# A change to a kernel

A Trainium2 kernel in Tile for eight cores. Each change is traced through the code before it is run; then its result is given, and at the end why.

## The inputs

From the reference program:

~~~python
D_MODEL = 1024
BATCH = 1
SEQ = 256
DEPTH = 2
GRID_W = 64
CTX_LEN = 256
EPS = 1e-6
ROPE_THETA = 10000.0
Q_BLOCK = 128
N_MOD = 6
CHUNK = 128
A_GROUPS = 4
A_WIDTH = 512
A_HEAD = A_WIDTH // A_GROUPS
B_WIDTH = 512
POOL_WINDOWS = (2, 4, 8, 16)
B_GROUP = B_WIDTH // len(POOL_WINDOWS)
AB_IN = 2 * A_WIDTH + B_WIDTH
AB_OUT = A_WIDTH + B_WIDTH
HEAD_DIM = 64
C_HEADS = 8
C_KV_HEADS = 2
C_Q = C_HEADS * HEAD_DIM
C_KV = C_KV_HEADS * HEAD_DIM
D_HEADS = 8
D_NOPE = 64
D_ROPE = 32
D_V = 64
Q_RANK = 384
KV_RANK = 256
OFF_KC = C_Q
OFF_VC = OFF_KC + C_KV
OFF_CQ = OFF_VC + C_KV
OFF_CKV = OFF_CQ + Q_RANK
OFF_KR = OFF_CKV + KV_RANK
CD_IN = OFF_KR + D_ROPE
CD_OUT = C_HEADS * HEAD_DIM + D_HEADS * D_V
D_FF = 2816
N_EXPERTS = 8
TOP_K = 2
D_FF_EXPERT = 2816
kernel_name = "hybrid_diffusion_prefix_trunk"
_drawn_inputs = setup_float32
def setup_float32(seed: int = 0) -> dict:
    key = jax.random.key(0)
    ks = iter(jax.random.split(key, 32))
    n_even = (DEPTH + 1) // 2
    n_odd = DEPTH // 2
    D = D_MODEL
    def nrm(shape, scale):
        return scale * jax.random.normal(next(ks), shape, jnp.float32)
    def gain(shape):
        return 1.0 + 0.1 * jax.random.normal(next(ks), shape, jnp.float32)
    return {
        "x": nrm((BATCH, SEQ, D), 1.0),
        "c": nrm((BATCH, D), 1.0),
        "ctx": nrm((BATCH, CTX_LEN, D), 1.0),
        "c_ctx": nrm((D,), 1.0),
        "ada_w": nrm((DEPTH, D, N_MOD * D), D ** -0.5),
        "ada_b": nrm((DEPTH, N_MOD * D), 0.02),
        "ab_w_in": nrm((n_even, D, AB_IN), D ** -0.5),
        "a_v_gain": gain((n_even, A_WIDTH)),
        "a_w_s": nrm((n_even, A_GROUPS, CHUNK, CHUNK), CHUNK ** -0.5),
        "a_b_s": gain((n_even, A_GROUPS, CHUNK)),
        "b_w_pool": nrm((n_even, len(POOL_WINDOWS), B_GROUP, B_GROUP), B_GROUP ** -0.5),
        "b_scale": gain((n_even, B_WIDTH)),
        "ab_w_out": nrm((n_even, AB_OUT, D), AB_OUT ** -0.5),
        "ffn_w_gate": nrm((n_even, D, D_FF), D ** -0.5),
        "ffn_w_up": nrm((n_even, D, D_FF), D ** -0.5),
        "ffn_w_down": nrm((n_even, D_FF, D), D_FF ** -0.5),
        "cd_w_in": nrm((n_odd, D, CD_IN), D ** -0.5),
        "c_q_gain": gain((n_odd, HEAD_DIM)),
        "c_k_gain": gain((n_odd, HEAD_DIM)),
        "d_cq_gain": gain((n_odd, Q_RANK)),
        "d_ckv_gain": gain((n_odd, KV_RANK)),
        "d_w_uq": nrm((n_odd, Q_RANK, D_HEADS * (D_NOPE + D_ROPE)), Q_RANK ** -0.5),
        "d_w_ukv": nrm((n_odd, KV_RANK, D_HEADS * (D_NOPE + D_V)), KV_RANK ** -0.5),
        "cd_w_out": nrm((n_odd, CD_OUT, D), CD_OUT ** -0.5),
        "moe_router": nrm((n_odd, D, N_EXPERTS), D ** -0.5),
        "moe_w_gate": nrm((n_odd, N_EXPERTS, D, D_FF_EXPERT), D ** -0.5),
        "moe_w_up": nrm((n_odd, N_EXPERTS, D, D_FF_EXPERT), D ** -0.5),
        "moe_w_down": nrm((n_odd, N_EXPERTS, D_FF_EXPERT, D), D_FF_EXPERT ** -0.5),
        "final_gain": gain((D,)),
    }
def setup_float32(seed=0):
    import zlib
    import numpy as np
    out = dict(_drawn_inputs(seed))
    spreads = {}
    factors = {'c_q_gain': 8.0, 'c_k_gain': 7.016, 'd_cq_gain': 3.794}
    for name, (base, spread) in spreads.items():
        noise = np.random.default_rng([zlib.crc32(name.encode()), seed]).standard_normal(out[name].shape)
        drawn = base * np.exp(spread * noise) if base else spread * noise
        out[name] = __import__('jax').numpy.asarray(drawn.astype(out[name].dtype))
    for name, factor in factors.items():
        out[name] = (out[name] * factor).astype(out[name].dtype)
    return out
def setup_inputs():
    return {k: jnp.asarray(v).astype(jnp.bfloat16) for k, v in setup_float32(0).items()}
~~~

## The kernel

This version passes the check below. Parts that the changes do not touch are left out, as marked.

~~~python
import numpy as np
import concourse.bass as bass
from concourse import mybir
BF = mybir.dt.bfloat16
F32 = mybir.dt.float32
H = mybir.dt.float16
I32 = mybir.dt.int32
ACT = mybir.ActivationFunctionType
OP = mybir.AluOpType
AX = mybir.AxisListType
G = [list(range(8))]
A8 = ("core_a", "core_b", "hbm")
EPS = 1e-6
NE = 8
FS = 352
MT = [(0, 128), (128, 128), (256, 96)]
MX = [0, 128, 224]
def input_shard_spec():
    return {
        "ada_w": (None, None, A8),
        "ada_b": (None, A8),
        "a_w_s": (None, None, ("core_b", "hbm"), None),
        "a_b_s": (None, None, ("core_b", "hbm")),
        "ffn_w_gate": (None, None, A8),
        "ffn_w_up": (None, None, A8),
        "ffn_w_down": (None, A8, None),
        "moe_w_gate": (None, None, None, A8),
        "moe_w_up": (None, None, None, A8),
        "moe_w_down": (None, None, A8, None),
    }
def _pool_table():
    t = np.zeros((8, 96, 4, 64), np.float32)
    for r in range(8):
        s = min(max(32 * r - 8, 0), 208)
        for g, w in enumerate((2, 4, 8, 16)):
            for i in range(32):
                pos = 32 * r + i
                lo = min(max(pos - w // 2, 0), 256)
                hi = min(max(pos - w // 2 + w, 0), 256)
                for q in range(lo, hi):
                    for v in range(2):
                        t[r, 48 * v + q - s, g, 32 * v + i] += 1.0 / (hi - lo)
                for v in range(2):
                    t[r, 48 * v + pos - s, g, 32 * v + i] -= 1.0
    return t
def _rope(rot):
    ax = rot // 2
    t = np.arange(256)
    inv = 10000.0 ** (-np.arange(0, ax, 2, dtype=np.float32) / ax)
    ang = np.concatenate([(t // 64)[:, None] * inv, (t % 64)[:, None] * inv], -1).astype(np.float32)
    return np.cos(ang), np.sin(ang)
def _rope_table():
    out = np.zeros((8, 64, 192), np.float32)
    cc, sc = _rope(64)
    cd, sd = _rope(32)
    for r in range(8):
        sl = slice(32 * r, 32 * r + 32)
        out[r, :32, 0:64] = np.concatenate([cc[sl], cc[sl]], 1)
        out[r, :32, 64:128] = np.concatenate([-sc[sl], sc[sl]], 1)
        out[r, :32, 128:160] = np.concatenate([cd[sl], cd[sl]], 1)
        out[r, :32, 160:192] = np.concatenate([-sd[sl], sd[sl]], 1)
        out[r, 32:, 0:64] = 1.0
        out[r, 32:, 128:160] = 1.0
    return out
def kernel(tc, ins, outs):
    nc = tc.nc
    V, S, T, P = nc.vector, nc.scalar, nc.tensor, nc.gpsimd
# ... lines 68 to 72 left out
    def sbpool(name, **kw):
        p = tc.sbuf_pool(name=name, bufs=1, **kw)
        es.append(p)
        return p.__enter__()
    wp = sbpool("wts")
    pers = sbpool("pers")
    cur = [pers]
    def phase(name):
        if cur[0] is not pers:
            es.pop().__exit__(None, None, None)
        cur[0] = sbpool(name, reuse_waits="tile") if name else pers
    psp = tc.psum_pool(name="ps", bufs=8)
    pp = psp.__enter__()
    def bank(dt=F32):
        return pp.tile([128, 512 if dt == F32 else 1024], dt, name="bank", tag="bank")
    PERS = set("cm zero iota1 iotaf eps dum xc s16a s16b vrow rtb gqk rtr ident triu onesD ones1 ct cth sil silf vec mine0 mine1 mt0 mt1 mods0 mods1 "
               "sc1_0 sc2_0 sc1_1 sc2_1 xT tmp sq hN rb h2 h1 rtf hb hm lg top nv0 ex".split())
    nrs = [0]
    def table(f, src=None):
        return S.activation(dum[:], eps[0:1, 0:1] if src is None else src, f, bias=eps[0:1, 0:1], scale=0.0)
    def rsq(dst, src, after=None):
        nrs[0] += 1
        t = at(list(dst.shape), F32, f"rsq{nrs[0]}")
        i = S.activation(t[:], src, ACT.Sqrt, bias=eps[0:dst.shape[0], 0:1])
        if after is not None:
            tc.add_manual_dep(i.ins, after.ins.name, NOSYNC, reason="table order")
        V.reciprocal(dst, t[:])
    def wt(shape, off, name, dt=BF):
        return wp.tile(shape, dt, name=name, tag=name, offset=off)
    def at(shape, dt, name, **kw):
        return (pers if name in PERS else cur[0]).tile(shape, dt, name=name, tag=name, **kw)
# ... lines 104 to 111 left out
    NOSYNC = mybir.DependencyInfo(mybir.DependencyClass.NoSync, mybir.DependencyReason.DATA)
    SYNC = mybir.DependencyInfo(mybir.DependencyClass.Sync, mybir.DependencyReason.DATA)
    gate = [None]
    depth = [2]
    def ldw(out, in_):
        i = ld(out=out, in_=in_)
        if gate[0] is not None:
            tc.add_manual_dep(i.ins, gate[0].ins.name, SYNC, reason="bulk load behind the exchange")
        if len(bulk) >= depth[0]:
            tc.add_manual_dep(i.ins, bulk[-depth[0]].ins.name, SYNC, reason="bulk load depth")
        bulk.append(i)
    def lds(out, in_):
        i = ld(out=out, in_=in_)
        tc.add_manual_dep(i.ins, bulk[-1].ins.name, NOSYNC, reason="small load behind the bulk load")
    xd, cd_ = ins["x"], ins["ctx"]
    vrow = at([96, 128], BF, "vrow")
    def lds2(out, in_):
        lds(out, in_)
    la = nc.scalar.dma_start
    GU = 11328
    DN = 6144
    w_ada0 = wt([128, 8, 768], 40960, "w_ada0")
    w_in = [wt([128, 8, 512], 8192 * i, f"w_in{i}") for i in range(3)]
    w_out = wt([128, 8, 1024], 24576, "w_out")
    w_fg = wt([128, 8, FS], 5 * GU, "w_fg")
    w_fu = wt([128, 8, FS], 5 * GU + 5632, "w_fu")
    w_fd = wt([128, 3, 1024], 6 * GU, "w_fd")
    w_ada1 = wt([128, 8, 768], 6 * GU + DN, "w_ada1")
# ... lines 140 to 143 left out
    def kp(src):
        return src.rearrange("(k p) n -> p k n", p=128)
    ada = ins["ada_w"]
    cm = at([128, 256], H, "cm")
# ... lines 148 to 150 left out
    def rows(p):
        return nc.s_assert_within(32 * p - 8 + 8 * ((7 - p) // 7) - 8 * (p // 7), 0, 208), nc.s_assert_within(128 * (p // 4), 0, 128)
    def own(p):
        return nc.s_assert_within(8 - 8 * ((7 - p) // 7) + 8 * (p // 7), 0, 16)
    def vload(a, b, src, q=nc.sync.dma_start):
        q(out=vrow[a:b, :], in_=src.rearrange("(k p) -> k p", p=128))
# ... lines 157 to 161 left out
    ld(out=cm[:], in_=c_mat[:])
    ldw(out=w_ada0[:, 0:4, :], in_=kp(ada[0, 0:512, :]))
    gpid = nc.gpsimd.partition_id()
    chunks = ((ld, pid, xd, tx), (nc.gpsimd.dma_start, gpid, cd_, tcx))
    for q, p, src, tt in chunks:
        q(out=tt[:], in_=src[0, bass.ds(rows(p)[1], 128), :])
    ldw(out=w_ada0[:, 4:8, :], in_=kp(ada[0, 512:1024, :]))
    for v, (q, p, src, tt) in enumerate(chunks):
        q(out=th[48 * v:48 * v + 48, :], in_=src[0, bass.ds(rows(p)[0], 48), :])
    win = ins["ab_w_in"]
    def ld_in(i):
        for h in range(2):
            ldw(out=w_in[i][:, 4 * h:4 * h + 4, :], in_=kp(win[0, 512 * h:512 * h + 512, 512 * i:512 * i + 512]))
    w_gu = [wt([128, 16 * FS], e * GU, f"w_gu{e}") for e in range(NE)]
    w_dn = [wt([128, 3, 1024], 8 * GU + e * DN, f"w_dn{e}") for e in range(NE)]
    def ld_down(dst, src):
        ldw(out=dst[:, 0:2, :], in_=src[0:256, :].rearrange("(m p) n -> p m n", p=128))
        ldw(out=dst[0:96, 2, :], in_=src[256:352, :])
    def ld_gu(es_, parts=(0, 1)):
        for e in es_:
            for a in parts:
                nm = ("moe_w_gate", "moe_w_up")[a]
                ldw(out=w_gu[e][:, 8 * FS * a:8 * FS * a + 8 * FS].rearrange("p (k n) -> p k n", k=8), in_=kp(ins[nm][0, e]))
    ld_in(1)
    idh = cm[:, 0:128]
# ... lines 187 to 195 left out
    iota1 = at([128, 256], BF, "iota1")
    P.iota(iota1[:], [[1, 256]], base=1, channel_multiplier=0, allow_small_or_imprecise_dtypes=True)
    iotaf = at([128, 512], H, "iotaf")
    P.iota(iotaf[:], [[1, 512]], base=1, channel_multiplier=0, allow_small_or_imprecise_dtypes=True)
    vt_ps = bank(BF)
    T.transpose(vt_ps[:, 0:16], vrow[0:16, :], ident[0:16, 0:16])
# ... lines 202 to 219 left out
    def warm(n, after, bk_=None):
        ps = bank() if bk_ is None else bk_
        for i in range(n):
            m_ = T.matmul(ps[:], zero[:], iotaf[:], start=True, stop=True)
            tc.add_manual_dep(m_.ins, after.ins.name, SYNC, reason="clock keep-alive")
    mis = []
    def ada_mods(l, w):
        ps = bank()
        pv = ps[:, 0:24].rearrange("p (i v) -> p i v", v=4)
        T.matmul(ps[:, 0:24], zero[:], iotaf[:, 0:24], start=True, stop=False, skip_group_check=True)
        for k in range(8):
            for i in range(6):
                T.matmul(pv[:, i, :], w[:, k, 128 * i:128 * i + 128], sil[:, k, :], start=False, stop=(k == 7), skip_group_check=True)
        m = at([128, 6, 2], F32, f"mine{l}")
        t = at([128, 6, 2], F32, f"mt{l}")
        vb = vec[:, 16 + 6 * l:22 + 6 * l].unsqueeze(2).to_broadcast([128, 6, 2])
        V.tensor_add(t[:], pv[:, :, 2:4], vb)
        mi = V.tensor_add(m[:], pv[:, :, 0:2], t[:])
        mis.append(mi)
        every = at([128, 8, 12], F32, f"mods{l}")
        gather(every[:], m[:].rearrange("p i v -> p (i v)"), "R p f -> S p R f", src=mi)
        M = every[:].rearrange("p r (i v) -> p (r i) v", v=2)
# ... lines 242 to 244 left out
        V.tensor_scalar_add(sc2[:], M[:, 32:40, :], 1.0)
        return dict(sh1=M[:, 0:8, :], sc1=sc1, g1=M[:, 16:24, :], sh2=M[:, 24:32, :], sc2=sc2, g2=M[:, 40:48, :])
    def xchg(out, in_, src=None, **kw):
        with tc.collective(replica_groups=G, shared_outs=[out], sems=1) as cc:
            (recv,) = cc.sems
            inc = cc.remote_dma_broadcast_einops(out, in_, remote_sem=recv, **kw)
            gate[0] = src or cc.last_trigger
            cc.wait_inc(recv, inc, acquire=[out])
    def xchg2(outs_, ins_, src=None, **kw):
        with tc.collective(replica_groups=G, shared_outs=[o[:] for o in outs_], sems=2) as cc:
            incs = [cc.remote_dma_broadcast_einops(o[:], i, remote_sem=r, **kw) for o, i, r in zip(outs_, ins_, cc.sems)]
            gate[0] = src or cc.last_trigger
            for o, r, n in zip(outs_, cc.sems, incs):
                cc.wait_inc(r, n, acquire=[o[:]])
    def gather(out, in_, pat, src=None, **kw):
        xchg(out, in_, src, repeat=pat, **kw)
    def a2a(out, in_, src=None, pat="R p S f -> S p R f"):
        xchg(out, in_, src, rearrange=pat)
# ... lines 263 to 266 left out
    def msq(i):
        t, n = tiles[i]
        return S.activation(junk[0:n, :], t[0:n, :], ACT.Square, scale=1.0 / 32, accum_out=ms[0:n, i:i + 1])
    msq(0)
    msq(1)
# ... lines 272 to 280 left out
    pt = at([96, 4, 64], H, "pt")
    lds(pt[:], c_pool[bass.ds(pid, 1), :, :, :].rearrange("a p g t -> (a p) g t"))
    bsb = at([128, 4, 32], BF, "bsb")
    lds(bsb[:], ins["a_b_s"][0:1].flatten().partition_broadcast(128).rearrange("a (g p) -> a g p", g=4))
# ... lines 285 to 287 left out
    for h in range(2):
        ldw(out=w_out[:, 4 * h:4 * h + 4, :], in_=kp(wo[0, 512 * h:512 * h + 512, :]))
    ldw(out=w_fg[:], in_=kp(ins["ffn_w_gate"][0]))
    ldw(out=w_fu[:], in_=kp(ins["ffn_w_up"][0]))
    ld_down(w_fd, ins["ffn_w_down"][0])
    V.tensor_copy(triu[:], cm[:, 128:256])
    hCH = [at([128, 8, 128], H, "hC0"), at([128, 8, 128], H, "hC1"), at([128, 8, 96], H, "hH")]
    def token_t(i):
# ... lines 296 to 298 left out
        tc.add_manual_dep(ti.ins, mis[0].ins.name, NOSYNC, reason="modulation vectors first")
# ... lines 300 to 303 left out
        if i:
            S.copy(out=hCH[i][:], in_=pv[:, :, 0:n])
        else:
            V.tensor_copy(hCH[i][:], pv[:, :, 0:n])
    token_t(0)
# ... lines 309 to 318 left out
    V.tensor_copy(xT[:].rearrange("p k (v t) -> p k v t", v=2),
                  pv[:, :, 0:96].rearrange("p k (v t) -> p k v t", v=2)[:, :, :, bass.ds(own(nc.vector.partition_id()), 32)])
    hH = hCH[2][:].rearrange("p k (v t) -> p k v t", v=2)
    def mod1(ap, k, v, eng):
        sc, sh = m0["sc1"][:, k, v:v + 1], m0["sh1"][:, k, v:v + 1]
        if eng == 2:
            P.tensor_scalar(ap, ap, sc, sh, OP.mult, OP.add)
        elif eng:
            S.activation(ap, ap, ACT.Identity, bias=sh, scale=sc)
        else:
            V.tensor_scalar(ap, ap, sc, sh, OP.mult, OP.add)
    for v in range(2):
# ... lines 331 to 365 left out
    S.copy(out=zb[:], in_=psz[0:96, :])
# ... lines 367 to 371 left out
    pool_t = at([128, 4, 64], H, "pool_t")
    S.copy(out=pool_t[:], in_=ppv)
    wsv = at([128, 2, 4, 32], H, "wsv")
    for v in range(2):
# ... lines 376 to 378 left out
    for g in range(4):
        for v in range(2):
            T.matmul(psv[:, g, v, :], vg[v][:, 128 * g:128 * g + 128], wsv[:, v, g, :], start=True, stop=True, skip_group_check=True)
    sb = at([128, 4, 2, 32], F32, "sb")
    for g in range(4):
# ... lines 384 to 387 left out
    for g in range(4):
        T.matmul(pyv[:, g, :], wpl[:, g, :], pool_t[:, g, :], start=True, stop=True, skip_group_check=True)
    V.tensor_mul(cat[:, 4:8, :], pyv, bscale.unsqueeze(2).to_broadcast([128, 4, 64]))
    tmp = at([128, 8, 64], F32, "tmp")
    def vb(a):
        return a.unsqueeze(3).to_broadcast([128, 8, 2, 32])
    def v4(a):
        return a.rearrange("p k (v t) -> p k v t", v=2)
    last = [None]
    sq = at([128, 8, 64], BF, "sq")
# ... lines 398 to 400 left out
    def resid(pss_, g, n=64, sc=None, st=None, np_=4, out=None, sh=None, wm=(0, 0)):
        st = bank() if st is None else st
        w = 8 // np_
        def bc(a, q):
            if n == 64:
                return a[:, q, :].unsqueeze(3).to_broadcast([128, q.stop - q.start, 2, 32])
            return a[:, q, 0:1].to_broadcast([128, q.stop - q.start, 32])
        def v4(a, q):
            return a[:, q, 0:n].rearrange("p k (v t) -> p k v t", v=2) if n == 64 else a[:, q, 0:n]
        for h in range(0, 8, w):
            q = slice(h, h + w)
            pv = pss_[h // 4][:, 0:4 * n].rearrange("p (k t) -> p k t", k=4)
            z = slice(h % 4, h % 4 + w)
            V.tensor_mul(v4(tmp, q), v4(pv, z), bc(g, q))
            last[0] = V.tensor_add(xT[:, q, 0:n], xT[:, q, 0:n], tmp[:, q, 0:n])
            si = S.activation(sq[:, q, 0:n], xT[:, q, 0:n], ACT.Square)
            for k in range(h, h + w):
                T.matmul(st[:, 0:n], onesD[:], sq[:, k, 0:n], start=(k == 0), stop=(k == 7))
            if wm[h // 4] and h % 4 == 4 - w:
                warm(wm[h // 4], si)
        V.tensor_mul(v4(xc, slice(0, 8)), v4(xT, slice(0, 8)), bc(sc, slice(0, 8)))
        rsq(rb[:, 0:n], st[:, 0:n])
        for h in (0, 4):
            q = slice(h, h + 4)
            last[0] = V.tensor_mul(hN[:, q, 0:n], xc[:, q, 0:n], rb[:, 0:n].unsqueeze(1).to_broadcast([128, 4, n]))
            if sh is not None:
                last[0] = V.tensor_add(v4(hN if out is None else out, q), v4(hN, q), bc(sh, q))
    pm2 = [bank(), bank()]
    for b_ in pm2:
        T.matmul(b_[:, 0:256], zero[:], iotaf[:, 0:256], start=True, stop=False, skip_group_check=True)
    for kh in (0, 4):
        for j in range(8):
            for k in range(kh, kh + 4):
                T.matmul(pm2[j // 4][:, 64 * (j % 4):64 * (j % 4) + 64], w_out[:, k, 128 * j:128 * j + 128], cat[:, k, :], start=False, stop=(k == 7), skip_group_check=True)
    h2 = at([128, 8, 64], H, "h2")
    resid(pm2, m0["g1"], 64, m0["sc2"], out=h2, sh=m0["sh2"], wm=(0, 9))
    table(ACT.Silu, rb[0:1, 0:1])
    warm(4, last[0])
    phase("ph_ffn")
    H2 = [at([128, 8, 256], H, f"H2{h}") for h in range(2)]
    xchg2(H2, [h2[:, 4 * h:4 * h + 4, :].rearrange("p k t -> p (k t)") for h in range(2)], src=last[0], repeat="R p f -> S p R f")
    ldw(out=w_ada1[:], in_=kp(ada[1]))
    for h in range(2):
        ldw(out=w_cd[:, 4 * h:4 * h + 4, :], in_=kp(ins["cd_w_in"][0, 512 * h:512 * h + 512, :]))
    ldw(out=w_uq[:], in_=kp(ins["d_w_uq"][0]))
    ldw(out=w_ukv[:], in_=kp(ins["d_w_ukv"][0]))
    vload(64, 72, ins["final_gain"][:], lds2)
    vload(72, 75, ins["d_cq_gain"][0, :], lds2)
    vload(75, 77, ins["d_ckv_gain"][0, :], lds2)
    rtb = at([64, 192], F32, "rtb")
    lds(rtb[:], c_rope[bass.ds(pid, 1), :, :].rearrange("a p t -> (a p) t"))
    gqk = at([64, 4, 64], BF, "gqk")
    for i, nm in enumerate(("c_q_gain", "c_k_gain")):
# ... lines 454 to 462 left out
    for m, (o, n) in enumerate(MT):
        pg, pu_ = bank(), bank()
        for w, ps in ((w_fg, pg), (w_fu, pu_)):
            for k in range(8):
                T.matmul(ps[0:n, :], w[:, k, o:o + n], H2v[k // 4][:, :, k % 4, :], start=(k == 0), stop=(k == 7))
        S.activation(sg[0:n, :], pg[0:n, :], ACT.Silu)
        V.tensor_mul(fact[0:n, m, :], sg[0:n, :], pu_[0:n, :])
    table(ACT.Sqrt, fact[0:1, 2, 0:1])
# ... lines 471 to 474 left out
    for hf in range(2):
        for j in range(4 * hf, 4 * hf + 4):
# ... lines 477 to 480 left out
            if j % 2:
                pi = S.copy(out=part[hf][:, :, j % 4, :], in_=src)
            else:
                V.tensor_copy(part[hf][:, :, j % 4, :], src)
    xchg2(fr, [p[:].rearrange("p s j t -> p s (j t)") for p in part], src=pi, rearrange="R p S f -> S p R f")
    co = ins["cd_w_out"][0]
    ldw(out=w_co[0:64, :, :], in_=co[0:512, :].rearrange("(r p) n -> p r n", p=64))
    ldw(out=w_co[64:128, :, :], in_=co[512:1024, :].rearrange("(r p) n -> p r n", p=64))
    ld_gu(range(0, 2))
    for hf in range(2):
        ps = bank()
        for r in range(8):
            T.matmul(ps[:, 0:256], idh, fr[hf][:, r, :], start=(r == 0), stop=(r == 7))
        psf.append(ps)
        if hf == 0:
            warm(3, pi)
# ... lines 497 to 509 left out
    tc.add_manual_dep(ci.ins, last[0].ins.name, NOSYNC, reason="late load")
    zp = []
    for a, b in ((1152, 1440), (768, 1152), (512, 768), (0, 512)):
        ps = bank()
        for k in range(8 if a else 4):
            T.matmul(ps[0:64, 0:b - a], h1[:, k, :], w_cd[:, k, a:b], start=(k == 0), stop=(k == 7))
        zp.append(ps)
    zA, zB, zC, zD = [z[0:64, :] for z in zp]
    pk = at([64, 8, 448], H, "pk")
# ... lines 519 to 527 left out
    S.activation(cn[:, 384:640], zA[:, 0:256], ACT.Copy, scale=st1[:, 11:12])
    S.copy(out=krs[:], in_=zA[:, 256:288])
    zn = at([64, 10, 64], H, "zn")
    sqr = at([64, 10, 64], H, "sqr")
    qi = [None]
    def qk_norm(z, a, b):
        qi[0] = S.activation(sqz[:, a:b, :], z, ACT.Square, scale=0.125)
        V.tensor_reduce(st1[:, a:b], sqz[:, a:b], AX.X, OP.add)
        rsq(st1[:, a:b], st1[:, a:b])
        V.tensor_mul(zn[:, a:b], z, st1[:, a:b].unsqueeze(2).to_broadcast([64, b - a, 64]))
        V.tensor_mul(sqr[:, a:b, 0:32], zn[:, a:b, 32:64], tabs[:, 1, a:b, 0:32])
        V.tensor_mul(sqr[:, a:b, 32:64], zn[:, a:b, 0:32], tabs[:, 1, a:b, 32:64])
        V.tensor_mul(zn[:, a:b], zn[:, a:b], tabs[:, 0, a:b])
# ... lines 541 to 552 left out
    for a in range(2):
        ps = bank()
        for k in range(3):
            T.matmul(ps[0:64, 0:384], cnT[:, k, :], w_uq[:, k, 384 * a:384 * a + 384], start=(k == 0), stop=(k == 2))
        qd.append(ps[0:64, 0:384].rearrange("p (h d) -> p h d", d=96))
    kvp = []
    for a in range(2):
        ps = bank()
        for k in range(2):
            T.matmul(ps[0:64, :], cnT[:, 3 + k, :], w_ukv[:, k, 512 * a:512 * a + 512], start=(k == 0), stop=(k == 1))
        kvp.append(ps[0:64, :].rearrange("p (h d) -> p h d", h=4))
    krr = at([64, 2, 32], F32, "krr")
    P.tensor_mul(krr[:, 0, 0:16], krs[:, 16:32], rtb[:, 160:176])
# ... lines 566 to 569 left out
    ai = V.tensor_add(pk[:, :, 0:64], zn[:, 0:8], sqr[:, 0:8])
    ci = S.copy(out=pk[:, :, 128:192].rearrange("p (a b) d -> p a b d", a=2),
           in_=zC[:, 128:256].rearrange("p (a d) -> p a d", a=2).unsqueeze(2).to_broadcast([64, 2, 4, 64]))
    tc.add_manual_dep(ci.ins, qi[0].ins.name, NOSYNC, reason="norms first")
    qr = at([64, 8, 2, 32], F32, "qr")
    qs = at([64, 8, 32], F32, "qs")
    def rt(a, b):
        return rtb[:, a:b].unsqueeze(1).to_broadcast([64, 8, b - a])
    for a in range(2):
        q4 = slice(4 * a, 4 * a + 4)
        S.copy(out=qs[:, q4], in_=qd[a][:, :, 64:96])
        S.copy(out=pk[:, q4, 192:256], in_=qd[a][:, :, 0:64])
    P.tensor_mul(qr[:, :, 0, 0:16], qs[:, :, 16:32], rt(160, 176))
    P.tensor_mul(qr[:, :, 0, 16:32], qs[:, :, 0:16], rt(176, 192))
    P.tensor_mul(qr[:, :, 1, :], qs[:], rt(128, 160))
    ri_ = V.tensor_add(pk[:, :, 256:288], qr[:, :, 0, :], qr[:, :, 1, :])
    tc.add_manual_dep(ri_.ins, ai.ins.name, NOSYNC, reason="last on the path")
    for a in range(2):
        q4 = slice(4 * a, 4 * a + 4)
        S.copy(out=pk[:, q4, 384:448], in_=kvp[a][:, :, 64:128])
        pi = S.copy(out=pk[:, q4, 288:352], in_=kvp[a][:, :, 0:64])
    rk = at([64, 8, 448], H, "rk")
    ti = table(ACT.Exp, pk[0:1, 7, 288:289])
# ... lines 593 to 605 left out
    V.tensor_copy(qT[0][:].rearrange("p (r t) -> p r t", r=8), pq[0:64, 0:512].rearrange("p (r t) -> p r t", r=8)[:, :, 0:32])
    S.copy(out=kT[0][:], in_=pq[64:128, 0:512])
    pq, pk_ = bank(H), bank(H)
    for r in range(8):
# ... lines 610 to 612 left out
    V.tensor_copy(qT[1][:], pq[0:96, 0:256])
    S.copy(out=kT[1][:], in_=pk_[0:96, 0:512])
    oT = at([128, 8, 32], H, "oT")
    mx = at([128, 4], F32, "mx")
# ... lines 617 to 621 left out
    def score(c):
        i, b = c // 2, c % 2
        sc = (64, 96)[i] ** -0.5
        ps = bank()
        T.matmul(ps[:], qT[i][:, 128 * b:128 * b + 128], kT[i][:], start=True, stop=True)
        scs.append(ps)
        r_ = V.tensor_reduce(mx[:, c:c + 1], ps[:], AX.X, OP.max)
        if prev[0] is not None:
            tc.add_manual_dep(r_.ins, prev[0].ins.name, NOSYNC, reason="softmax order")
        m_ = prev[0] = V.tensor_scalar_mul(mx[:, c:c + 1], mx[:, c:c + 1], -sc)
        e_ = S.activation(pr[c][:], ps[:], ACT.Exp, bias=mx[:, c:c + 1], scale=sc, accum_out=sm[:, c:c + 1])
        return e_, m_
    e0, m1_ = score(0)
    e1, _ = score(1)
# ... lines 636 to 638 left out
    for c in range(4):
# ... lines 640 to 644 left out
            T.transpose(pt_[:, 128 * r:128 * r + 128], pr[c][:, 128 * r:128 * r + 128], idh)
        if b:
            S.copy(out=prT[c][:].rearrange("p r q -> p (r q)"), in_=pt_[:, 0:512])
        else:
            V.tensor_copy(prT[c][:].rearrange("p r q -> p (r q)"), pt_[:, 0:512])
        for r in range(4):
            T.matmul(pso[64 * i:64 * i + 64, 128 * b:128 * b + 128], v2[:, r, 64 * i:64 * i + 64], prT[c][:, r, :], start=(r == 0), stop=(r == 3), skip_group_check=True)
        if b:
            oi = V.tensor_copy(oT[64 * i:64 * i + 64].rearrange("p r t -> p (r t)"), pso[64 * i:64 * i + 64, 0:256])
    ro = at([128, 8, 32], H, "ro")
    table(ACT.Sqrt, prT[3][0:1, 0, 0:1])
    a2a(ro[:], oT[:], src=oi)
    ld_gu([4], [1])
    ld_gu([5])
    pm2 = [bank(), bank()]
    for j in range(8):
        for r in range(8):
            T.matmul(pm2[j // 4][:, 32 * (j % 4):32 * (j % 4) + 32], w_co[:, r, 128 * j:128 * j + 128], ro[:, r, :], start=(r == 0), stop=(r == 7), skip_group_check=True)
    resid(pm2, m1["g1"], 32, m1["sc2"], sh=m1["sh2"])
    table(ACT.Exp, rb[0:1, 0:1])
    psl = bank()
    for k in range(8):
        T.matmul(psl[0:32, 0:8], hN[:, k, 0:32], rtf[:, k, :], start=(k == 0), stop=(k == 7))
    hb = at([128, 8, 32], H, "hb")
    S.copy(out=hb[:], in_=hN[:, :, 0:32])
    pst = bank(H)
    for k in range(8):
        T.transpose(pst[0:32, 128 * k:128 * k + 128], hb[:, k, :], idh)
    hm = at([32, 1032], H, "hm")
    S.copy(out=hm[:, 0:512], in_=pst[0:32, 0:512])
    S.copy(out=hm[:, 512:1024], in_=pst[0:32, 512:1024])
    lg = at([32, 8], F32, "lg")
    V.tensor_copy(lg[:], psl[0:32, 0:8])
    top = at([32, 8], F32, "top")
    V.max(top[:], lg[:])
    nv0 = at([32, 2], F32, "nv0")
    V.tensor_scalar_mul(nv0[:, 0:1], top[:, 0:1], -1.0)
    ex = at([32, 8], F32, "ex")
    S.activation(ex[:], lg[:], ACT.Exp, bias=nv0[:, 0:1])
    V.scalar_tensor_tensor(lg[:], lg[:], top[:, 1:2], ex[:], OP.is_ge, OP.mult)
    V.tensor_reduce(nv0[:, 1:2], lg[:], AX.X, OP.add)
    V.reciprocal(nv0[:, 1:2], nv0[:, 1:2])
    hi = V.tensor_scalar_mul(hm[:, 1024:1032], lg[:], nv0[:, 1:2])
    table(ACT.Silu, hm[0:1, 1024:1025])
    phase("ph_moe")
    hall = at([128, 2, 1032], H, "hall")
    gather(hall[:], hm[:], "R (p b) f -> S (R p) b f", sizes={"b": 2}, src=hi)
    depth[0] = 4
    def ld_dn(e):
        src = ins["moe_w_down"][0, e]
        ldw(out=w_dn[e][:, 0:2, :], in_=src[0:256, :].rearrange("(m p) n -> p m n", p=128))
        ldw(out=w_dn[e][:, 2, :], in_=src[224:352, :])
    for e in range(2):
        ld_dn(e)
    ld_gu([6])
    for e in range(2, 4):
        ld_dn(e)
    ld_gu([7])
    for e in range(4, 8):
        ld_dn(e)
    psp.__exit__(None, None, None)
    with tc.psum_pool(name="mps", bufs=1) as mp:
        pp = [mp.tile([128, 4, 256], F32, name=f"pp{i}", tag=f"pp{i}") for i in range(3)]
        gb = [mp.tile([128, 512], F32, name=f"gb{i}", tag=f"gb{i}") for i in range(2)]
        two = [p[:].rearrange("p a n -> p (a n)")[:, 512 * h:512 * h + 512] for p in pp for h in range(2)]
        bk = two[0:4] + [g[:] for g in gb] + two[4:6]
        ET = mybir.EngineType
        ri = at([1, 24], I32, "ri")
        sizes = (1, 256, 4, 2, 1024)
        for z, v in enumerate(sizes):
            V.memset(ri[0:1, 16 + z:17 + z], v)
        why = "the counts are clamped to 1..256 and the starts to 256..768 just before the load"
        def vals(eng, a, b, lo, hi):
            return nc.values_load_multi_w_load_instructions(ri[0:1, a:b], engines=[eng], min_val=lo, max_val=hi,
                                                            skip_runtime_bounds_check_because=why)[1]
        const = {}
        for nm, et in (("pe", ET.PE), ("act", ET.Activation), ("dve", ET.DVE)):
            z = 1 if nm == "pe" else 5
            const[nm] = dict(zip(sizes, vals(et, 16, 16 + z, 1, 1024)))
        sgm = [at([128, 256], F32, f"sgm{i}") for i in range(2)]
        for i in range(2):
            P.memset(sgm[i][:], 0.0)
        for i in (4, 5):
            T.matmul(bk[i], zero[:], iotaf[:], start=True, stop=True)
        mk = at([128, 2, 8], BF, "mk")
        V.tensor_scalar(mk[:], hall[:, :, 1024:1032], 0.0, None, OP.is_gt)
        rkp = bk[0][:, 0:24].rearrange("p (a e) -> p a e", a=3)
        T.matmul(rkp[:, 2, :], ones1[:], mk[:, 0, :], start=True, stop=False, skip_group_check=True)
        T.matmul(rkp[:, 2, :], ones1[:], mk[:, 1, :], start=False, stop=True, skip_group_check=True)
        T.matmul(rkp[:, 0, :], triu[:], mk[:, 0, :], start=True, stop=True, skip_group_check=True)
        T.matmul(rkp[:, 1, :], ones1[:], mk[:, 0, :], start=True, stop=False, skip_group_check=True)
        T.matmul(rkp[:, 1, :], triu[:], mk[:, 1, :], start=False, stop=True, skip_group_check=True)
        V.tensor_scalar(ri[:, 0:8], rkp[0:1, 2, :], 1.0, 256.0, OP.max, OP.min)
        r1 = at([128, 2, 8], F32, "r1")
        V.scalar_tensor_tensor(r1[:], rkp[:, 0:2, :], 1.0, mk[:], OP.add, OP.mult)
        cnt = at([128, 8], F32, "cnt")
        cnti = V.tensor_copy(cnt[:], rkp[:, 2, :])
        smt = at([128, 4, 256], H, "smt")
        yc = [at([128, 4, 1024], H, f"yc{i}") for i in range(2)]
        sub = tc.sbuf_pool(name="sub1", bufs=1, reuse_waits="tile")
        cur[0] = sub.__enter__()
        pe_t = [at([128, 2, 256], BF, f"pe{e}") for e in range(4)]
        mul = [None]
        yc0 = [None]
        def onehot(e):
            for b in range(2):
                i = V.tensor_scalar(pe_t[e % 4][:, b, :], iota1[:], r1[:, b, e:e + 1], None, OP.is_equal)
                if mul[0] is not None:
                    tc.add_manual_dep(i.ins, mul[0].ins.name, NOSYNC, reason="after the product")
        onehot(0)
        gt = at([128, 2, 8], F32, "gt")
        mkf = at([128, 2, 8], F32, "mkf")
        cum = at([128, 9], F32, "cum")
        V.memset(cum[:, 0:1], 0.0)
        one8 = at([128, 8], F32, "one8")
        V.memset(one8[:], 1.0)
        V.tensor_tensor_scan(cum[:, 1:9], one8[:], cnt[:], 0.0, OP.mult, OP.add)
        V.tensor_scalar(ri[:, 8:16], cum[0:1, 0:8], 512.0, 256.0, OP.min, OP.add)
        onehot(1)
        regs = {}
        cnts = {}
        def shapes(nm, en, base, pats):
            eng, c = {"pe": T, "act": S, "dve": V}[en], const[en]
            full = [[(c.get(a, a) if isinstance(a, int) else a, c.get(b, b) if isinstance(b, int) else b) for a, b in p + [(1, 1)] * (4 - len(p))]
                    for p in pats]
            for q in range(0, 8, 4):
                eng.move_shape([eng.shape_register(base + q + z) for z in range(4)], full[q:q + 4])
            regs[nm] = [eng.shape_register(base + q) for q in range(8)]
        for nm, et in (("pe", ET.PE), ("act", ET.Activation), ("dve", ET.DVE)):
            cnts[nm] = vals(et, 0, 8, 1, 256)
        shapes("pe", "pe", 0, [[(1, v)] for v in cnts["pe"]])
        shapes("act", "act", 0, [[(1, v), (256, 4)] for v in cnts["act"]])
        shapes("act1", "act", 8, [[(1, v)] for v in cnts["act"]])
        def later_shapes():
            for nm, et, base in (("dve", ET.DVE, 0), ("act", ET.Activation, 16)):
                offs = vals(et, 8, 16, 256, 768)
                shapes(nm + "_in", nm, base, [[(1, v), (256, 4), (0, 2)] for v in cnts[nm]])
                shapes(nm + "_out", nm, base + 8, [[(1, v), (1024, 4), (o, 2)] for v, o in zip(cnts[nm], offs)])
        hg = [at([128, 8, 256], BF, f"hg{i}") for i in range(2)]
        fa = [at([128, 3, 256], BF, f"fa{i}") for i in range(3)]
        def gather_mm(e, g, pb=None):
            pb = pp[0] if pb is None else pb
            for a in range(4):
                k = 4 * g + a
                for b in range(2):
                    T.matmul(pb[:, a, :].shape_from_register(regs["pe"][e]), hall[:, b, 128 * k:128 * k + 128],
                             pe_t[e % 4][:, b, :].shape_from_register(regs["pe"][e]), start=(b == 0), stop=(b == 1), skip_group_check=True)
            dst = hg[e % 2][:, 4 * g:4 * g + 4, :]
            S.activation(dst.shape_from_register(regs["act"][e]), pb[:].shape_from_register(regs["act"][e]), ACT.Copy)
        ng = [0]
        def gu_mm(e, m):
            o = MX[m]
            pb = gb[ng[0] % 2][:].rearrange("p (a n) -> p a n", a=2)
            ng[0] += 1
            for a in range(2):
                for k in range(8):
                    T.matmul(pb[:, a, :].shape_from_register(regs["pe"][e]), w_gu[e][:, (8 * a + k) * FS + o:(8 * a + k) * FS + o + 128],
                             hg[e % 2][:, k, :].shape_from_register(regs["pe"][e]), start=(k == 0), stop=(k == 7), skip_group_check=True)
            s_ = sgm[m % 2]
            S.activation(s_[:].shape_from_register(regs["act1"][e]), pb[:, 0, :].shape_from_register(regs["act1"][e]), ACT.Silu)
            mul[0] = V.tensor_mul(fa[e % 3][:, m, :], s_[:], pb[:, 1, :])
            if m == 1 and yc0[0] is not None:
                tc.add_manual_dep(mul[0].ins, yc0[0].ins.name, NOSYNC, reason="bank first")
            if m == 2:
                V.memset(fa[e % 3][0:32, 2, :], 0.0)
        def spread(pb):
            return pb[:].unsqueeze(1).to_broadcast([128, 4, 4, 256])
        def down_mm(e, g, pb=None):
            pb = pp[1 + g] if pb is None else pb
            for a in range(4):
                j = 4 * g + a
                for m in range(3):
                    T.matmul(pb[:, a, :].shape_from_register(regs["pe"][e]), w_dn[e][:, m, 128 * j:128 * j + 128],
                             fa[e % 3][:, m, :].shape_from_register(regs["pe"][e]), start=(m == 0), stop=(m == 2), skip_group_check=True)
            if g:
                S.activation(yc[g][:].shape_from_register(regs["act_out"][e]), spread(pb).shape_from_register(regs["act_in"][e]), ACT.Copy)
            else:
                yc0[0] = V.tensor_scalar(yc[g][:].shape_from_register(regs["dve_out"][e]), spread(pb).shape_from_register(regs["dve_in"][e]), 1.0, None,
                                         OP.mult)
        cp = at([128, 2, 8], F32, "cp")
        chi = at([128, 2, 4], F32, "chi")
        scm = at([128, 2, 512], H, "scm")
        scl = at([128, 512], H, "scl")
        gather_mm(0, 0)
        gather_mm(0, 1, pp[1])
        later_shapes()
        P.tensor_copy(gt[:], hall[:, :, 1024:1032])
        P.tensor_copy(mkf[:], mk[:])
        P.tensor_tensor(cp[:], r1[:], cum[:, 0:8].unsqueeze(1).to_broadcast([128, 2, 8]), OP.add)
        P.tensor_mul(cp[:], cp[:], mkf[:])
        def scatter_matrix(e):
            def after(i):
                tc.add_manual_dep(i.ins, mul[0].ins.name, NOSYNC, reason="after the product")
            if e == 1:
                after(V.tensor_reduce(chi[:, :, 0:1], cp[:], AX.X, OP.max))
                after(V.tensor_reduce(chi[:, :, 1:2], cp[:], AX.X, OP.add))
                after(V.tensor_reduce(chi[:, :, 3:4], gt[:], AX.X, OP.add))
                P.tensor_sub(chi[:, :, 1:2], chi[:, :, 1:2], chi[:, :, 0:1])
                after(V.tensor_tensor(cp[:], cp[:], chi[:, :, 0:1].to_broadcast([128, 2, 8]), OP.is_equal))
                P.tensor_mul(cp[:], cp[:], gt[:])
            if e == 2:
                after(V.tensor_reduce(chi[:, :, 2:3], cp[:], AX.X, OP.add))
                P.tensor_sub(chi[:, :, 3:4], chi[:, :, 3:4], chi[:, :, 2:3])
            b = (e - 2) % 2
            if e in (2, 3):
                P.tensor_scalar(scm[:, b, :], iotaf[:], chi[:, b, 0:1], chi[:, b, 2:3], OP.is_equal, OP.mult)
            if e in (4, 5):
                P.tensor_scalar(scl[:], iotaf[:], chi[:, b, 1:2], chi[:, b, 3:4], OP.is_equal, OP.mult)
                P.tensor_add(scm[:, b, :], scm[:, b, :], scl[:])
        for e in range(NE):
            more = e + 1 < NE
            gu_mm(e, 2)
            if e + 2 < NE:
                onehot(e + 2)
            if e == NE - 1:
                b7 = bk[0].bitcast(H).rearrange("p (s t) -> p s t", s=4)
                for s in range(4):
                    for b in range(2):
                        T.transpose(b7[:, s, 128 * b:128 * b + 128], scm[:, b, 128 * s:128 * s + 128], idh)
                S.copy(out=smt[:, 0:2], in_=b7[:, 0:2])
                V.tensor_copy(smt[:, 2:4], b7[:, 2:4])
            if e >= 1:
# ... lines 867 to 880 left out
        def slots(hf, s, bi):
            pb = bk[bi].bitcast(H)[:, 512 * (s % 2):512 * (s % 2) + 512]
            for j in range(4):
                T.transpose(pb[:, 128 * j:128 * j + 128], yc[hf][:, j, 256 + 128 * s:256 + 128 * s + 128], idh)
            if s % 2:
                S.copy(out=ys[hf][:, s, :], in_=pb)
            else:
                V.tensor_copy(ys[hf][:, s, :], pb)
        def scat(hf, j):
            return bk[((4, 5), (3, 1))[hf][j // 2]][:, 256 * (j % 2):256 * (j % 2) + 256]
        def scatter(hf):
            for j in range(4):
                for s in range(4):
                    T.matmul(scat(hf, j), ys[hf][:, s, 128 * j:128 * j + 128], smt[:, s, :], start=(s == 0), stop=(s == 3), skip_group_check=True)
        def pack(hf):
            for j in range(4):
                src = scat(hf, j).rearrange("p (b s t) -> p s t b", b=2, s=8)
                dst = part2[hf][:, :, j, :].rearrange("p s (t b) -> p s t b", b=2)
                if j % 2:
                    S.copy(out=dst, in_=src)
                else:
                    i = V.tensor_copy(dst, src)
            return i
        for hf, bi in enumerate((3, 1)):
            slots(hf, 0, bi)
            slots(hf, 1, bi)
        down_mm(NE - 1, 0, pp[2])
        down_mm(NE - 1, 1, pp[1])
        for hf, bi in enumerate((6, 0)):
            slots(hf, 2, bi)
# ... lines 911 to 922 left out
        for hf in range(2):
            pb = bk[3 + hf]
            S.copy(out=hb[:, 4 * hf:4 * hf + 4, :], in_=hN[:, 4 * hf:4 * hf + 4, 0:32])
            pb = pb.bitcast(H)
            for k in range(4):
                T.transpose(pb[0:32, 128 * k:128 * k + 128], hb[:, 4 * hf + k, :], idh)
            if hf:
                V.tensor_copy(hmo[hf][:], pb[0:32, 0:512])
            else:
                S.copy(out=hmo[hf][:], in_=pb[0:32, 0:512])
        xchg2(oall, [h[:] for h in hmo], repeat="R p f -> S p R f")
        for hf, q in enumerate((nc.sync, nc.scalar)):
# ... lines 935 to 939 left out
~~~

## The check

Each version is built for the chip and then run in the instruction-level simulator with its race detector on. The run must end, and the outputs must be finite and agree with the reference within bounds. A version can fail by a data race, a semaphore race, a deadlock, NaN or inf, wrong values, a read of memory that it has not written, or a refusal by the build. The simulator fills memory that was never written with NaN and refuses most reads of bytes that still belong to an earlier tile. Tile gives a tile its slot at its first write; tiles of one tag take their slots in the order in which the code first writes them, while other ready work may be reordered; a deadlock over slots is found when the kernel is built.

## Change 1, to the kernel above

~~~diff
--- before.py
+++ after.py
@@ -14,7 +14,8 @@
 NE = 8
 FS = 352
 MT = [(0, 128), (128, 128), (256, 96)]
-MX = [0, 128, 224]
+MX = [0, 128, 256]
+MW = [128, 128, 96]
 def input_shard_spec():
     return {
         "ada_w": (None, None, A8),
@@ -687,15 +688,15 @@
     hi = V.tensor_scalar_mul(hm[:, 1024:1032], lg[:], nv0[:, 1:2])
     table(ACT.Silu, hm[0:1, 1024:1025])
     phase("ph_moe")
+    def ld_dn(e):
+        src = ins["moe_w_down"][0, e]
+        ldw(out=w_dn[e][:, 0:2, :], in_=src[0:256, :].rearrange("(m p) n -> p m n", p=128))
+        ldw(out=w_dn[e][0:96, 2, :], in_=src[256:352, :])
+    ld_dn(0)
     hall = at([128, 2, 1032], H, "hall")
     gather(hall[:], hm[:], "R (p b) f -> S (R p) b f", sizes={"b": 2}, src=hi)
     depth[0] = 4
-    def ld_dn(e):
-        src = ins["moe_w_down"][0, e]
-        ldw(out=w_dn[e][:, 0:2, :], in_=src[0:256, :].rearrange("(m p) n -> p m n", p=128))
-        ldw(out=w_dn[e][:, 2, :], in_=src[224:352, :])
-    for e in range(2):
-        ld_dn(e)
+    ld_dn(1)
     ld_gu([6])
     for e in range(2, 4):
         ld_dn(e)
@@ -762,6 +763,7 @@
         V.tensor_scalar(ri[:, 8:16], cum[0:1, 0:8], 512.0, 256.0, OP.min, OP.add)
         onehot(1)
         regs = {}
+        lastoff = []
         cnts = {}
         def shapes(nm, en, base, pats):
             eng, c = {"pe": T, "act": S, "dve": V}[en], const[en]
@@ -778,6 +780,7 @@
         def later_shapes():
             for nm, et, base in (("dve", ET.DVE, 0), ("act", ET.Activation, 16)):
                 offs = vals(et, 8, 16, 256, 768)
+                lastoff.append(offs[-1])
                 shapes(nm + "_in", nm, base, [[(1, v), (256, 4), (0, 2)] for v in cnts[nm]])
                 shapes(nm + "_out", nm, base + 8, [[(1, v), (1024, 4), (o, 2)] for v, o in zip(cnts[nm], offs)])
         hg = [at([128, 8, 256], BF, f"hg{i}") for i in range(2)]
@@ -793,20 +796,18 @@
             S.activation(dst.shape_from_register(regs["act"][e]), pb[:].shape_from_register(regs["act"][e]), ACT.Copy)
         ng = [0]
         def gu_mm(e, m):
-            o = MX[m]
+            o, w = MX[m], MW[m]
             pb = gb[ng[0] % 2][:].rearrange("p (a n) -> p a n", a=2)
             ng[0] += 1
             for a in range(2):
                 for k in range(8):
-                    T.matmul(pb[:, a, :].shape_from_register(regs["pe"][e]), w_gu[e][:, (8 * a + k) * FS + o:(8 * a + k) * FS + o + 128],
+                    T.matmul(pb[0:w, a, :].shape_from_register(regs["pe"][e]), w_gu[e][:, (8 * a + k) * FS + o:(8 * a + k) * FS + o + w],
                              hg[e % 2][:, k, :].shape_from_register(regs["pe"][e]), start=(k == 0), stop=(k == 7), skip_group_check=True)
             s_ = sgm[m % 2]
-            S.activation(s_[:].shape_from_register(regs["act1"][e]), pb[:, 0, :].shape_from_register(regs["act1"][e]), ACT.Silu)
-            mul[0] = V.tensor_mul(fa[e % 3][:, m, :], s_[:], pb[:, 1, :])
+            S.activation(s_[0:w, :].shape_from_register(regs["act1"][e]), pb[0:w, 0, :].shape_from_register(regs["act1"][e]), ACT.Silu)
+            mul[0] = V.tensor_mul(fa[e % 3][0:w, m, :], s_[0:w, :], pb[0:w, 1, :])
             if m == 1 and yc0[0] is not None:
                 tc.add_manual_dep(mul[0].ins, yc0[0].ins.name, NOSYNC, reason="bank first")
-            if m == 2:
-                V.memset(fa[e % 3][0:32, 2, :], 0.0)
         def spread(pb):
             return pb[:].unsqueeze(1).to_broadcast([128, 4, 4, 256])
         def down_mm(e, g, pb=None):
@@ -814,8 +815,16 @@
             for a in range(4):
                 j = 4 * g + a
                 for m in range(3):
-                    T.matmul(pb[:, a, :].shape_from_register(regs["pe"][e]), w_dn[e][:, m, 128 * j:128 * j + 128],
-                             fa[e % 3][:, m, :].shape_from_register(regs["pe"][e]), start=(m == 0), stop=(m == 2), skip_group_check=True)
+                    T.matmul(pb[:, a, :].shape_from_register(regs["pe"][e]), w_dn[e][0:MW[m], m, 128 * j:128 * j + 128],
+                             fa[e % 3][0:MW[m], m, :].shape_from_register(regs["pe"][e]), start=(m == 0), stop=(m == 2), skip_group_check=True)
+                if e == NE - 1 and a % 2:
+                    z = slice(a - 1, a + 1)
+                    if a == 1:
+                        V.tensor_copy(yc[g][:, z, bass.ds(lastoff[0], 256)], pb[:, z, :])
+                    else:
+                        S.copy(out=yc[g][:, z, bass.ds(lastoff[1], 256)], in_=pb[:, z, :])
+            if e == NE - 1:
+                return
             if g:
                 S.activation(yc[g][:].shape_from_register(regs["act_out"][e]), spread(pb).shape_from_register(regs["act_in"][e]), ACT.Copy)
             else:
~~~

### Trace

1. The diff, in order.
 - `MX[2]` goes from 224 to 256, and `MW = [128, 128, 96]` is new. The third d_ff tile becomes columns 256..351.
 - `ld_dn` moves above the `hall` gather and loads `w_dn[e][0:96, 2, :]` from rows 256..351. `ld_dn(0)` is issued before the gather, and `ld_dn(1)` after it.
 - `lastoff` collects the DVE and Activation register values of the last start.
 - `gu_mm` works on partitions `0:w` of gb, sgm and fa; the memset of `fa[0:32, 2]` is gone.
 - `down_mm` contracts over `0:MW[m]`. For e = 7 it copies `pb[:, z, :]` into `yc` at a dynamic 256-column window and returns before the register-shaped copy.

2. Tile cover. Previously columns 224..351 were computed with the first 32 rows zeroed, leaving 96 live rows. Now o = 0, 128, 256 with w = 128, 128, 96 ends at 352 = FS. The weight slice for a=1, k=7, m=2 is 15·352+256 = 5536 to 5632 = 16·352, inside `w_gu`. Down rows 256..351 meet the same fa rows 0..95. The sum is over the same 352 terms, once each.

3. Are unwritten partitions 96..127 of tile 2 read? The matmul writes `pb[0:96]`, Silu writes `s_[0:96]`, the product reads `s_[0:w]` and `pb[0:w, 1, :]`, and down reads `w_dn[e][0:96, 2]` with `fa[...][0:96, 2]`. All four stop at 96. Operands start at partition 0, so the VectorE inputs share a quadrant.

4. Columns past the count in `gu_mm`. The product reads 256 columns of `pb[:, 1, :]`, while the matmul writes only v of them. Two printed lines fill the remainder: `T.matmul(bk[i], zero[:], iotaf[:], start=True, stop=True)` for i = 4, 5, which are gb0 and gb1, 512 columns each; and `P.memset(sgm[i][:], 0.0)`. Those cover it for every m.

5. The moved load. `w_dn[0]` occupies 90624..96768. At the call, `bulk` is non-empty, `depth[0]` is 2 and `gate[0]` is `oi` from the a2a, an instruction already traced, so the dependencies point backwards. The name `ld_dn` is defined before both uses. The later gather sets the gate to `hi`, which does not wait on that load. No cycle arises here. Whether a hidden weight occupies those bytes beforehand is left out, but Tile tracks such tiles.

6. Dynamic window. `later_shapes` runs DVE first and then Activation, so `lastoff[0]` is a DVE value used by V and `lastoff[1]` an Activation value used by S. `later_shapes()` is called before any e = 7 work. The bound is 256..768, and 768+256 = 1024, the width of `yc`. The engines match and the window stays inside.

7. What does the 256-wide write spoil? With 512 routed entries, start7 + count7 = 256+512 = 768. `slots` reads 256..767 at most, so the excess lands at 768 and above. If an earlier expert has count 0, its clamped column is overwritten by the next expert as before. Expert 7 is written last, so nothing useful is lost.

8. Banks for e = 7. `two` lists pp0, pp1, pp2 halves; `bk = two[0:4] + gb + two[4:6]`, so pp1 is bk[2], bk[3] and pp2 is bk[6], bk[7]. Each `pb` is 4·256 fp32 = 4096 bytes, two banks. After a=1 V reads columns a=0,1 (first bank); after a=3 S reads a=2,3 (second bank). While V reads the first bank, TensorE writes the second, so the collision rule of the Trainium skill's "PSUM — Partial Sum Buffer" is kept; the matmul-to-copy dependency is by tile access.

9. Which columns of `pb` do those copies read, and who wrote them? The matmul output is `pb[:, a, :].shape_from_register(regs["pe"][e])`, where that shape is `[(1, v)]`: v columns, v = count of expert 7. The copy reads `pb[:, z, :]`, all 256 columns for two values of a. With 512 entries over eight experts the mean is 64, so columns v..255 need another writer.

10. Printed writers of pp2 before `down_mm(NE - 1, 0, pp[2])`. Ordinary down work with g = 1 uses pp[1+1] = pp2 and writes only each expert's v columns, so after experts 0..6 the written part reaches max(v). Covering column 255 would need one expert chosen by all 256 tokens. `slots(hf, 0, bi)` and `slots(hf, 1, bi)` use banks 3 and 1. `b7` and `rkp` lie in bk[0]. The zeroing matmuls touch bk[4] and bk[5] only. `gather_mm` uses pp0 and once pp1, also v columns. No printed line writes pp2's tail. Hidden lines 867 to 880 are not guessed at; the passing version's readers of pp were all register-shaped in the printed code, so no fill was needed there.

11. Could earlier contents make it legal? Before `psp.__exit__` the eight banks held tiles of the "ps" pool. pp2 is a new tile named `pp2` in "mps", and its tail bytes were not written under that name. They still belong to an earlier tile or were never filled, and the check refuses such a read. Harmless placement past 768 does not help, because the read itself happens in `V.tensor_copy`.

12. pp1, second call. bk[3] is filled by the fp16 transposes of slots 0 and 1 (2 × 1024 bytes), so a=2,3 are covered by stale fp16 pairs read as fp32, possibly large after conversion, though outside the read slots. bk[2] (a=0,1) has only v-column writers in print, the same question as pp2. It comes later than pp2.

13. Weighing. The tile split, weights, load order, register ownership and window bounds hold. The full-width read of a partially written PSUM tile, first at `down_mm(7, 0, pp[2])` with a == 1, happens on every schedule unless an unseen line fills it. The version is expected to be stopped by a read of bytes that pp2 has not written; inf from stale halves would come afterwards.

Verdict before the run: it reads memory that it has not written, or goes out of bounds (chance of passing: 14 in 100).

### Result

The version was refused by the build.

~~~text
AssertionError: this matmul with shape_from_register operands is refused. Verified on hardware, with 128 partitions in rhs and in out at tile_position (0, 0): bf16 without a perf_mode; fp8 DoubleRow / DoubleRowSwInterleave without is_transpose. Got perf_mode=None, rhs dtype bfloat16, 128 partitions in rhs and 96 in out at (0, 0), is_transpose=false on TRN2
~~~

## Trying a fix

The message accepts register-shaped bf16 matmuls only with 128 partitions in rhs and out. Its 128 and 96 come from `gu_mm` at m = 2: `hg` has 128, `pb[0:w]` has `MW[2]` = 96. `down_mm` makes the same slip with 96 in rhs. A full tile must end at column 352, so it starts at 224; from 256 it would run past `w_gu`. Plain matmuls would read `hg` columns past the count. Hence the overlapping tile, its 32 zeroed rows and the matching down rows return. Steps 9 to 12 name another fault: expert 7's copies read 256 columns where the matmuls write only the count. This repair fills pp1 and pp2, then bank 3 again, since fp16 transposes of `slots` overwrite it. Early load and split copies stay.

~~~diff
--- before.py
+++ after.py
@@ -15,6 +15,5 @@
 FS = 352
 MT = [(0, 128), (128, 128), (256, 96)]
-MX = [0, 128, 256]
-MW = [128, 128, 96]
+MX = [0, 128, 224]
 def input_shard_spec():
     return {
@@ -692,5 +691,5 @@
         src = ins["moe_w_down"][0, e]
         ldw(out=w_dn[e][:, 0:2, :], in_=src[0:256, :].rearrange("(m p) n -> p m n", p=128))
-        ldw(out=w_dn[e][0:96, 2, :], in_=src[256:352, :])
+        ldw(out=w_dn[e][:, 2, :], in_=src[224:352, :])
     ld_dn(0)
     hall = at([128, 2, 1032], H, "hall")
@@ -726,5 +725,5 @@
         for i in range(2):
             P.memset(sgm[i][:], 0.0)
-        for i in (4, 5):
+        for i in range(2, 8):
             T.matmul(bk[i], zero[:], iotaf[:], start=True, stop=True)
         mk = at([128, 2, 8], BF, "mk")
@@ -797,16 +796,18 @@
         ng = [0]
         def gu_mm(e, m):
-            o, w = MX[m], MW[m]
+            o = MX[m]
             pb = gb[ng[0] % 2][:].rearrange("p (a n) -> p a n", a=2)
             ng[0] += 1
             for a in range(2):
                 for k in range(8):
-                    T.matmul(pb[0:w, a, :].shape_from_register(regs["pe"][e]), w_gu[e][:, (8 * a + k) * FS + o:(8 * a + k) * FS + o + w],
+                    T.matmul(pb[:, a, :].shape_from_register(regs["pe"][e]), w_gu[e][:, (8 * a + k) * FS + o:(8 * a + k) * FS + o + 128],
                              hg[e % 2][:, k, :].shape_from_register(regs["pe"][e]), start=(k == 0), stop=(k == 7), skip_group_check=True)
             s_ = sgm[m % 2]
-            S.activation(s_[0:w, :].shape_from_register(regs["act1"][e]), pb[0:w, 0, :].shape_from_register(regs["act1"][e]), ACT.Silu)
-            mul[0] = V.tensor_mul(fa[e % 3][0:w, m, :], s_[0:w, :], pb[0:w, 1, :])
+            S.activation(s_[:].shape_from_register(regs["act1"][e]), pb[:, 0, :].shape_from_register(regs["act1"][e]), ACT.Silu)
+            mul[0] = V.tensor_mul(fa[e % 3][:, m, :], s_[:], pb[:, 1, :])
             if m == 1 and yc0[0] is not None:
                 tc.add_manual_dep(mul[0].ins, yc0[0].ins.name, NOSYNC, reason="bank first")
+            if m == 2:
+                V.memset(fa[e % 3][0:32, 2, :], 0.0)
         def spread(pb):
             return pb[:].unsqueeze(1).to_broadcast([128, 4, 4, 256])
@@ -816,6 +817,6 @@
                 j = 4 * g + a
                 for m in range(3):
-                    T.matmul(pb[:, a, :].shape_from_register(regs["pe"][e]), w_dn[e][0:MW[m], m, 128 * j:128 * j + 128],
-                             fa[e % 3][0:MW[m], m, :].shape_from_register(regs["pe"][e]), start=(m == 0), stop=(m == 2), skip_group_check=True)
+                    T.matmul(pb[:, a, :].shape_from_register(regs["pe"][e]), w_dn[e][:, m, 128 * j:128 * j + 128],
+                             fa[e % 3][:, m, :].shape_from_register(regs["pe"][e]), start=(m == 0), stop=(m == 2), skip_group_check=True)
                 if e == NE - 1 and a % 2:
                     z = slice(a - 1, a + 1)
@@ -915,4 +916,5 @@
             slots(hf, 1, bi)
         down_mm(NE - 1, 0, pp[2])
+        T.matmul(bk[3], zero[:], iotaf[:], start=True, stop=True)
         down_mm(NE - 1, 1, pp[1])
         for hf, bi in enumerate((6, 0)):
~~~

Every register-shaped matmul again has 128 partitions in rhs and out, and the fills give the full-width copies finite written columns, as they already do for gb. The 32 zeroed rows keep the sum at 352 terms. Excess columns land at 768 and above, within 1024. Remaining risks are the long-lived `lastoff` registers, a dynamic-window form that the build may refuse, the moved load, and the left-out lines 867 to 880. They leave a moderate doubt. Chance of passing: 68 in 100.

The patched version passed the check.

The run confirms that the patched version builds and agrees with the reference in the simulator; it was not run on a chip. The patch cures the fault for the check and gives up the non-overlapping tile. The fills were not tested alone. "then bank 3 again" is not a must: the transposes left that bank written, and the excess lands past what `slots` reads. "run past `w_gu`" holds only for a = 1, k = 7; elsewhere the slice enters the next block.

## Why change 1 failed

The rule comes from the build's message: a bf16 matmul with `shape_from_register` operands is verified on hardware only with 128 partitions both in rhs and in out. Before the change, `MX` ending in 224 kept every such matmul at full height, and the memset of 32 rows of `fa` kept the repeated columns from counting twice.

On a chip. The build refuses this version, so no program exists and nothing reaches a chip.

The trace in hindsight. Step 3 is right about the data but left out the deciding question. It asked only whether anything read rows 96..127, and never whether a register-shaped matmul may have 96 output or contraction partitions. The printed code gave a hint: the passing kernel overlapped its tiles, loaded `src[224:352, :]` and cleared 32 rows, while the static FFN used `ps[0:n, :]` with n = 96.

Step 13 went wrong in "The tile split ... hold", and its forecast of a stop at a read of pp2 was wrong too: the build refused the version before any run.

Steps 9 to 11 named a second fault, the read of 256 columns where the printed matmuls wrote only v. It was never reached, and lines 867 to 880 are not shown. The patched version keeps that read but fills all of pp1 and pp2 first; no run had the fault alone. Step 10 is false where it says that the printed readers of pp were all register-shaped: `V.tensor_copy(cnt[:], rkp[:, 2, :])`, the copies of `b7` and those in `slots` read banks of pp0, pp1 and pp2 with static shapes, but only columns that static matmuls or transposes had filled.

To carry over. When a change narrows the partitions of a matmul whose operands use `shape_from_register`, check both the rhs and the out counts against the counts that the builder's message lists as verified, 128 and 128, before tracing the data. An overlapped tile with zeroed rows in the old code is a sign of such a limit.
